# A change to a kernel

A Trainium2 kernel in raw Bass. Each change is traced through the code before it is run; then its result is given, and at the end why.

## The inputs

From the reference program:

~~~python
D_MODEL = 1024
BATCH = 1
SEQ = 1024
DEPTH = 1
GRID_W = 64
CTX_LEN = 256
HEAD_DIM = 64
A_HEADS = 8
A_KV_HEADS = 2
A_WINDOW = 128
A_BLOCK = 128
B_HEADS = 8
NA_MAX_KH = 8
NA_KW = 16
NA_ROW_BLOCK = 2
A_WIDTH = A_HEADS * HEAD_DIM
A_KV_WIDTH = A_KV_HEADS * HEAD_DIM
B_WIDTH = B_HEADS * HEAD_DIM
MIX_WIDTH = A_WIDTH + B_WIDTH
IN_COLS = A_WIDTH + 2 * A_KV_WIDTH + 3 * B_WIDTH
FFN_HIDDEN = -(-8 * D_MODEL // (3 * 256)) * 256
N_MOD = 6
ROPE_BASE = 10000.0
EPS = 1e-6
CHUNK = 64
N_MIXERS = 4
GLA_HEADS = 4
GLA_DK = (D_MODEL // 2) // GLA_HEADS
GLA_DV = D_MODEL // GLA_HEADS
GLA_GATE_RANK = 16
GLA_TAU = 16.0
GLA_IN = 2 * GLA_HEADS * GLA_DK + 2 * GLA_HEADS * GLA_DV + GLA_GATE_RANK
POOL_WINDOWS = (2, 4, 8, 16)
POOL_GROUPS = len(POOL_WINDOWS)
POOL_GW = D_MODEL // POOL_GROUPS
SSD_DINNER = 2 * D_MODEL
SSD_HEADDIM = 64
SSD_HEADS = SSD_DINNER // SSD_HEADDIM
SSD_GROUPS = 4
SSD_HPG = SSD_HEADS // SSD_GROUPS
SSD_STATE = 128
SSD_CONV = 4
SB_HEADS = 16
def setup_inputs(seed=0):
    out = dict(first_inputs(seed))
    for name, value in second_inputs(seed + 1).items():
        if name != "x":
            out[name + "_2"] = value
    return out
def setup_inputs(seed=0):
    import zlib
    import numpy as np
    out = dict(_drawn_inputs(seed))
    spreads = {}
    factors = {'norm1_g': 3.813,
     'qn_a': 8.0,
     'kn_a': 8.0,
     'sink_a': 8.0,
     'qn_b': 8.0,
     'kn_b': 8.0,
     'rpb_b': 8.0,
     'on_a': 3.027,
     'on_b': 3.03,
     'ffn_norm_w_2': 4.519,
     'final_norm_w_2': 2.851,
     'gla_norm_w_2': 5.305,
     'ffn_conv_b_2': 4.504}
    for name, (base, spread) in spreads.items():
        noise = np.random.default_rng([zlib.crc32(name.encode()), seed]).standard_normal(out[name].shape)
        drawn = base * np.exp(spread * noise) if base else spread * noise
        out[name] = __import__('jax').numpy.asarray(drawn.astype(out[name].dtype))
    for name, factor in factors.items():
        out[name] = (out[name] * factor).astype(out[name].dtype)
    return out
~~~

## The kernel

This version passes the check below. Parts that the changes do not touch are left out, as marked.

~~~python
from contextlib import ExitStack
import numpy as np
import concourse.bass as bass
from concourse import mybir
F = mybir.dt.float32
R = mybir.dt.float32r
BF = mybir.dt.bfloat16
ALU = mybir.AluOpType
ACT = mybir.ActivationFunctionType
AX = mybir.AxisListType.X
KB = 1024
BIG = 1.0e30
C_ID, C_ONE, C_BLK, C_PERM, C_SUF, C_DV, C_ML, C_MR = [128 * i for i in range(8)]
C_IND = 1024
C_EPS = 1026
C_N = 1032
# ... lines 17 to 23 stand in the diff
FIRST_BLOCKS = [(0, 0), (1, 0), (2, 0), (0, 1), (1, 1), (2, 1), (3, 0), (3, 1)]
NF = len(FIRST_BLOCKS)
ORDER = (1, 5, 2, 6, 7, 3, 4)
PART = {1: "b11", 2: "b21", 6: "t2", 7: "t3", 5: "t1", 3: "b22", 4: "t4"}
PROD = [None] * NF + [(q, p) for q in range(2, NPAIR) for p in ORDER]
AT = {_p: _t for _t, _p in enumerate(PROD)}
NP = len(PROD)
DNG = [4, 2, 4, 4, 4, 4]
GROUP = [_g for _g, _n in enumerate(DNG) for _ in range(_n)]
# ... lines 33 to 52 left out
    def mark(self, event):
        self.n += 1
        assert self.at.setdefault(event, self.n) == self.n, event
        return self.sem, 1
# ... lines 57 to 65 left out
class Slots:
    def __init__(self, n):
        self.n, self.i, self.of, self.back, self.held = n, 0, {}, [[] for _ in range(n)], None
    def take(self, e, name, *back):
# ... lines 70 to 73 left out
        for signal, event in self.back[j]:
            e.wait_ge(*signal(event))
# ... lines 76 to 90 left out
def slab_of(kind, m=0):
    return PLAN.index((kind, m))
def slab_src(T, s):
    kind, m = PLAN[s]
    return T["w_" + kind][m], 1024
def load_src(T, f, r):
# ... lines 97 to 99 left out
    k0, k = sum(DNG[:g]), DNG[g]
    return T["w_d" + f[1]][m][:, 128 * k0:128 * (k0 + k)], 128 * k
UNITS = [("k", 0, True)] + [("k", m, False) for m in range(4)] + [("q", m, True) for m in range(4)]
UNITS += [("v", m, False) for m in range(5)] + [("q", m, False) for m in range(4)]
NU = len(UNITS)
ROPED, VALUES = 8, 13
HEADS = []
for _p in range(4):
    HEADS += [("a", _p, _p), ("a", _p + 4, _p)]
for _p in range(4):
    HEADS += [("b", 2 * _p, _p + 4), ("b", 2 * _p + 1, _p + 4)]
B_START = [0, 0, 0, 128, 256, 384, 512, 512]
B_SIZE = [512, 512, 576, 576, 576, 576, 512, 512]
B_COL = [6 * 64, 4 * 64, 896, 896, 896, 896, 2 * 64, 0]
ITEMS = []
for _n, (_kind, _h, _p) in enumerate(HEADS):
    for _b in range(8):
        if _kind == "a":
            _b0, _b1 = max(_b - 1, 0), min(_b + 1, 7)
            ITEMS.append((_n, _kind, _h, _p, _b, 128 * _b0, 128 * (_b1 - _b0 + 1)))
        else:
            ITEMS.append((_n, _kind, _h, _p, _b, B_START[_b], B_SIZE[_b]))
NI = len(ITEMS)
def scan_steps(x):
    return [(x // 2, 8 * (x % 2) + c) for c in range(8)] if 0 <= x < 8 else []
LAST_HALF = [1 if 256 + _it[6] > 512 else 0 for _it in ITEMS]
HEAD_LOADS, _z = [], [0, 0]
for _n, (_kind, _h, _p) in enumerate(HEADS):
    _z[_n % 2] += 3 if _n < 2 or _kind == "b" else 1
    HEAD_LOADS.append(_z[_n % 2])
TT = {("nm", _k): _k % 3 for _k in range(8)}
def res_event(res, m, final=True):
    return (res, 1) if final and m == 7 else res
def build(nc, T, out):
# ... lines 134 to 137 left out
    vec = at("vec", o, [128, V_N], F); o += V_N * 4
    mv = at("mv", o, [128, M_N], F); o += M_N * 4
# ... lines 140 to 142 left out
    snk = at("snk", o, [128, 16], F); o += 64
# ... lines 144 to 156 left out
    AH = o
# ... lines 158 to 180 left out
    P_QB, P_KA, P_KB, P_V = U, U + 16 * KB, U + 21 * KB, U + 41 * KB
# ... lines 182 to 192 left out
    vv = at("vv", P_V, [128, 10, 640], F)
# ... lines 194 to 204 left out
    pt = at("pt", AH + 11 * KB, [128, 2, 2, 7, 128], R)
# ... lines 206 to 213 left out
    bt = [at(f"bt{z}", a, [128, 1472], F) for z, a in enumerate([AH + 46 * KB, AH + 52 * KB])]
# ... lines 215 to 249 left out
    with ExitStack() as ctx:
        S = [ctx.enter_context(nc.psum_tensor(f"S{i}", [128, 1024], F)) for i in range(3)]
# ... lines 252 to 254 left out
        def signal(name):
            signals.append(Signal(sem(name)))
            return signals[-1]
        def landing(name, n, per=1):
            return Landing([sem(f"{name}{i}") for i in range(n)], per)
        l_const, l_crow, l_cs, l_cb, l_sink = (landing("l_" + n, 1, k) for n, k in
                                               (("const", 3), ("crow", 2), ("cs", 1), ("cb", 1), ("sink", 1)))
        l_x, l_raw, l_mod, l_mr, l_bias = (landing("l_" + n, k) for n, k in
                                           (("x", 8), ("raw", 3), ("mod", 4), ("mr", 3), ("bias", 2)))
        s_head = [sem("l_head0"), sem("l_head1")]
        l_xt, l_spill, l_w2, l_out = landing("l_xt", 8), landing("l_spill", 1, 8), landing("l_w2", 1), landing("l_out", 1, 8)
        l_rf, l_hid, l_hl = landing("l_rf", 4), landing("l_hid", 2), landing("l_hl", 8)
        l_keep = landing("l_keep", 8)
        w_hi, w_lo = signal("w_hi"), signal("w_lo")
        made, summed, turned = signal("made"), signal("summed"), signal("turned")
        mod_made, roped = signal("mod_made"), signal("roped")
# ... lines 271 to 277 stand in the diff
        d_mod, d_mv, d_xr, d_hh, d_hl, d_ev = (signal("d_" + n) for n in ("mod", "mv", "xr", "hh", "hl", "ev"))
        d_nrm, d_rp, d_set, d_ot, d_nm, d_pl = (signal("d_" + n) for n in ("nrm", "rp", "set", "ot", "nm", "pl"))
        d_rdn, d_mr, d_k, d_osc, d_res, d_y = (signal("d_" + n) for n in ("rdn", "mr", "k", "osc", "res", "y"))
        d_mul, d_fh, d_gz, d_gt, d_kd, d_st = (signal("d_" + n) for n in ("mul", "fh", "gz", "gt", "kd", "st"))
        d_gn, d_tap, d_fin = signal("d_gn"), signal("d_tap"), signal("d_fin")
        a_cp, a_th, a_shift = signal("a_cp"), signal("a_th"), signal("a_shift")
        d_c, d_u, d_s, d_t, d_tl, p_tl = (signal(n) for n in ("d_c", "d_u", "d_s", "d_t", "d_tl", "p_tl"))
        p_xr, p_hl, p_rope, p_k, p_v = (signal("p_" + n) for n in ("xr", "hl", "rope", "k", "v"))
        p_out, p_osc, p_x2, p_fl, p_gsq = (signal("p_" + n) for n in ("out", "osc", "x2", "fl", "gsq"))
# ... lines 287 to 331 left out
        def unit_rs(u):
            return rsl if u == NU - 1 else rsq if u > VALUES else rs
        def unit_tile(u):
            kind, m, rope = UNITS[u]
            if kind == "q":
                return (qa if rope else qb)[:, m, :], 1024
            return (ka[:, :] if rope else kb[:, m, :]), 1280
        def tensor_program(e):
# ... lines 340 to 363 left out
            def gemm(name, w, ready, ready_lo, back, back_c=None, cx=None, fill=(), mm=128, mark=None):
# ... lines 365 to 368 left out
                for k in range(8):
# ... lines 370 to 375 left out
                    elif mark is not None:
# ... lines 377 to 426 left out
            e.wait_ge(*a_set("csl"))
# ... lines 428 to 444 left out
            e.wait_ge(*a_set("masks"))
            for n in range(12):
                e.matmul(S[1][:, 0:512], idb[:, :], mlb[:, :].unsqueeze(1).to_broadcast([128, 4, 128]), start=True, stop=True)
            def unit_sums(u, j=None):
                kind, m, rope = UNITS[u]
                if u == NU - 2:
                    SL.i = 0
                if kind == "v":
# ... lines 453 to 455 left out
                    e.wait_ge(*d_ev(u))
# ... lines 457 to 472 left out
            def unit_rope(u):
                kind, m, rope = UNITS[u]
                if not rope:
                    return
                dst = ka[:, :] if kind == "k" else qa[:, m, :]
# ... lines 478 to 481 left out
                e.matmul(S[j][:, 512:1024], pm, dst[:, 512:1024], start=True, stop=True).then_inc(*roped.mark(u))
# ... lines 483 to 513 left out
            def keep_warm(n):
                k = take_bank()
                e.wait_ge(*a_set("masks"))
# ... lines 517 to 524 left out
            def scores(i):
                n, kind, h, p, b, k0, L = ITEMS[i]
# ... lines 527 to 530 left out
                else:
                    e.wait_ge(*a_exp(i - 2))
                if i >= 6:
                    e.wait_ge(*a_out(i - 6))
# ... lines 535 to 542 left out
                D, Q = S[s], qs[z][:, 128 * b:128 * b + 128]
# ... lines 544 to 557 left out
            def turn_weights(i):
                n, kind, h, p, b, k0, L = ITEMS[i]
                nt = (256 + L + 127) // 128
                e.wait_ge(*a_exp(i))
# ... lines 562 to 570 left out
            def weigh(i):
                n, kind, h, p, b, k0, L = ITEMS[i]
# ... lines 573 to 584 left out
            for i in range(NI + 4):
# ... lines 586 to 590 left out
                else:
                    if i < NI + 2:
                        e.wait_ge(*a_exp(i - 2))
                    e.wait_ge(*a_out(i - 6))
# ... lines 595 to 605 left out
            def turn_out(k):
# ... lines 607 to 610 left out
                for half in range(2):
                    if k:
                        ML.take(e, ("turn", k, half), (a_hh, ("out", k, half)), (d_hl, ("out", k, half)))
                    dst = turned_out(k, half)
# ... lines 615 to 841 left out
        def scalar_program(e):
            def split_hi(w):
# ... lines 844 to 849 left out
                elif w >= 2:
                    e.wait_ge(*made(w - 2))
                if w == FIRST["out"]:
                    e.wait_ge(*d_nm(NI - 1))
                e.activation(flat(wh[:, w % 2, :, :])[:, 0:n], raw[:, w % 3, 0:n], ACT.Copy).then_inc(*w_hi.mark(w))
            e.wait_ge(*l_const(0))
            e.activation(csl[:, :], csl[:, :], ACT.Silu).then_inc(*a_set.mark("csl"))
            e.activation(idb[:, :], ID, ACT.Copy)
            e.activation(mlb[:, :], cst[:, C_ML:C_ML + 128], ACT.Copy)
            e.activation(mrb[:, :], cst[:, C_MR:C_MR + 128], ACT.Copy).then_inc(*a_set.mark("masks"))
            for k in range(8):
                if k == 1:
                    e.wait_ge(*l_crow(0))
                    e.activation(flat(crow[:, :, :]), flat(crow[:, :, :]), ACT.Silu).then_inc(*a_set.mark("crow"))
# ... lines 864 to 872 left out
            e.activation(rs[:, :], rs[:, :], ACT.Exp, scale=-0.5).then_inc(*a_rs.mark("ms"))
            split_hi(0)
            split_hi(1)
            for k in range(8):
                xk = xw[:, k, :]
                e.wait_ge(*d_xr(k))
                e.activation(xk[:, 0:1024], xk[:, 0:1024], ACT.Identity, bias=mv[:, M_MOD + k:M_MOD + k + 1]).then_inc(*a_aff.mark(k))
                e.activation(xk[:, 1024:1280], xk[:, 1024:1280], ACT.Identity,
                             bias=mv[:, M_CMOD + k:M_CMOD + k + 1]).then_inc(*a_aff.mark(("c", k)))
                e.wait_ge(*a_aff(k))
                e.activation(hh[:, k, :], xk[:, 0:1024], ACT.Copy).then_inc(*a_hh.mark(("in", k)))
                e.wait_ge(*a_aff(("c", k)))
                e.activation(hch[:, k, :], xk[:, 1024:1280], ACT.Copy).then_inc(*a_hh.mark(("inc", k)))
            def unit_norm(u):
                kind, m, rope = UNITS[u]
                j = SL.of["sum", u]
                if kind == "v":
# ... lines 890 to 893 left out
                    e.activation(vv[:, 0:8, c:c + 128], S[j][:, :].rearrange("p (a b) -> p a b", b=128), ACT.Copy)
                    e.activation(vv[:, 8:10, c:c + 128], M[jc][:, 0:256].rearrange("p (a b) -> p a b", b=128), ACT.Copy).then_inc(*a_vv.mark(u))
                    return
                dst, w = unit_tile(u)
                e.wait_ge(*d_ev(u))
# ... lines 899 to 903 left out
                e.activation(sq[:, 0:w], dst[:, 0:w], ACT.Square).then_inc(*a_sq.mark(u))
                if u == NU - 1:
# ... lines 906 to 911 left out
                rs = unit_rs(u)
# ... lines 913 to 919 left out
                e.activation(rs[:, 0:w], rs[:, 0:w], ACT.Exp, scale=-0.5).then_inc(*a_rs.mark(u))
# ... lines 921 to 924 left out
            e.activation(cb[:, :], cb[:, :], ACT.Silu).then_inc(*a_set.mark("cb"))
            for s in range(2, NU):
                if s == NU - 1:
                    e.wait_ge(*made(NU - 2))
                    e.wait_ge(*p_rope(ROPED))
                    e.activation(qs[0][0:64, :], qa[0:64, 0, :], ACT.Copy).then_inc(*a_k.mark(("q", 0)))
                    e.activation(kh[0][0:64, :], ka[0:64, :], ACT.Copy).then_inc(*a_k.mark(("k", 0)))
                unit_norm(s - 1)
                if s + 2 < NU:
                    split_hi(s + 2)
                if s == VALUES:
                    e.wait_ge(*a_vv(VALUES - 1))
                    e.wait_ge(*p_rope(ROPED))
                    for n in range(2):
                        e.activation(vh[:, n, :, 0:64], vv[:, :, 64 * n:64 * n + 64], ACT.Copy).then_inc(*a_k.mark(("v", n)))
            e.wait_ge(*l_sink(0))
            e.activation(snk[:, 8:16], snk[:, 0:8], ACT.Copy, scale=-1.0).then_inc(*a_set.mark("sink"))
            unit_norm(NU - 1)
# ... lines 943 to 947 left out
                    e.wait_ge(*a_osq(("sq", c - 1)))
                else:
                    e.wait_ge(*d_set("ii"))
                e.activation(osq[:, :], (oa, ob)[n][:, b, :], ACT.Square, accum_out=oss[:, c:c + 1]).then_inc(*a_osq.mark(("sq", c)))
            def out_ln(n):
                o8 = slice(8 * n, 8 * n + 8)
                e.wait_ge(*a_osq(("sq", 8 * n + 7)))
                e.activation(ors[:, o8], oss[:, o8], ACT.Ln, bias=EPS, scale=1.0 / 512).then_inc(*a_osq.mark(("ln", n)))
            def out_exp(n):
                o8 = slice(8 * n, 8 * n + 8)
# ... lines 958 to 968 stand in the diff
                        c = 8 * (n % 4) + b - 3
                        e.wait_ge(*a_exp(i - 4))
                        e.activation(dsn[:, c:c + 4], nmx[:, c:c + 4], ACT.Exp, bias=snk[:, h:h + 1]).then_inc(*a_sink.mark((n, b // 4)))
                if 1 <= i <= NI:
                    k0, L = ITEMS[i - 1][5:]
                    nt = (256 + L + 127) // 128
                    for half in range(1 + LAST_HALF[i - 1]):
                        x = min(4, nt - 4 * half)
                        k = BANK[i - 1, half]
                        src = S[2][:, 512 * k:512 * k + 128 * x]
                        e.wait_ge(*turned((i - 1, half)))
                        if i >= 3:
                            e.wait_ge(*weighed(i - 3))
                        e.activation(flat(pt[:, (i - 1) % 2, 0, 4 * half:4 * half + x, :]), src, ACT.Copy).then_inc(*a_pt.mark((i - 1, half)))
                if i < NI:
                    n, kind, h, p, b, k0, L = ITEMS[i]
                    c, w = b + 8 * (n % 4), 256 + L
# ... lines 986 to 991 stand in the diff
                        e.wait_ge(*summed(NU - 1))
                        e.activation(rsl[:, :], S[SL.of["sum", NU - 1]][:, :], ACT.Copy).then_inc(*a_ln.mark(NU - 1))
                if i >= 4:
                    n, kind, h, p, b, k0, L = ITEMS[i - 4]
                    e.wait_ge(*joined(i - 4))
                    if i == 4:
                        e.wait_ge(*d_nrm(NU - 2))
                    e.activation((oa if kind == "a" else ob)[:, b, 64 * h:64 * h + 64], S[i % 2][:, 960:1024],
                                 ACT.Copy).then_inc(*a_out.mark(i - 4))
                if 68 <= i < 76:
                    out_square(0, i - 68, (7, 1) if i == 68 else None)
                if i == 76:
                    out_ln(0)
                    e.wait_ge(*a_ln(NU - 1))
# ... lines 1006 to 1008 left out
                    e.activation(rsl[:, :], rsl[:, :], ACT.Exp, scale=-0.5).then_inc(*a_rs.mark(NU - 1))
                if i == NI:
# ... lines 1011 to 1013 left out
                if i == NI + 2:
# ... lines 1015 to 1017 left out
            def turn_out(k):
                g = vec[:, V_ONA + k:V_ONA + k + 1]
                for half in range(2):
                    e.wait_ge(*turned(("out", k, half)))
                    e.activation(hh[:, k, HALF[half]], turned_out(k, half), ACT.Copy, scale=g).then_inc(*a_hh.mark(("out", k, half)))
# ... lines 1023 to 1036 left out
            def rstd(tag, dst):
                j = SL.of[tag]
                for c, r in enumerate(HALF):
                    e.wait_ge(*summed((tag, c)))
                    e.activation(dst[:, r], S[j][:, r], ACT.Ln, bias=EPS).then_inc(*a_ln.mark((tag, c)))
                for c, r in enumerate(HALF):
                    e.wait_ge(*a_ln((tag, c)))
                    e.activation(dst[:, r], dst[:, r], ACT.Exp, scale=-0.5).then_inc(*a_rs.mark((tag, c)))
            def normed(tag):
                rstd(tag, rs2)
                for c, r in enumerate(HALF):
                    e.wait_ge(*d_y((tag, 0, c)))
                    e.activation(hh[:, 0, r], tt_[:, TT[tag, 0], r], ACT.Copy).then_inc(*a_hh.mark((tag, 0) if c else (tag, 0, 0)))
                for k in range(1, 8):
                    e.wait_ge(*d_y((tag, k)))
                    e.activation(hh[:, k, :], tt_[:, TT[tag, k], :], ACT.Copy).then_inc(*a_hh.mark((tag, k)))
# ... lines 1053 to 1063 left out
            def block_hi(f, w0, n):
# ... lines 1065 to 1069 left out
                elif n >= 2:
                    e.wait_ge(*made(w0 + (6 if n < 4 else 7)))
                x = block_src(f, n)
                e.activation(flat(wbh[wslot(f, n)][:, :, :])[:, 0:x.shape[1]], x, ACT.Copy).then_inc(*w_hi.mark((f, n)))
# ... lines 1074 to 1083 left out
            def part_hi(f, part, j):
# ... lines 1085 to 1089 left out
                e.activation(th[part][:, j, :], src, ACT.Copy).then_inc(*a_th.mark((f, part, j)))
            def keep(f, t):
# ... lines 1092 to 1096 left out
                e.activation(cp1[:, q % 2, :], quarter(q, p), ACT.Copy).then_inc(*a_cp.mark((f, q)))
# ... lines 1098 to 1101 left out
            def tap(q, s):
# ... lines 1103 to 1109 left out
                e.activation(buf[:, s, :], ub[:, 2 * (q % 2) + s, 2:1026], ACT.Identity, scale=vec[:, V_CW + 88 + n:V_CW + 89 + n],
                             bias=vec[:, V_CB + n:V_CB + n + 1]).then_inc(*a_tap.mark(("f2", q, s)))
# ... lines 1112 to 1115 left out
            def after(f, w0, t):
# ... lines 1117 to 1121 left out
                if f == "f1" and q % 2 == 0:
                    if p == 6:
                        gate(q, 11)
                    elif p == 3:
# ... lines 1126 to 1136 left out
            def ffn(f, w0, tag, shift, out_tag):
# ... lines 1138 to 1163 left out
                for s in range(3):
                    n = FIRST_BLOCKS.index((s, 1))
                    e.wait_ge(*made((f, n)))
                    if f == "f2":
                        e.activation(ub[:, s, 2:1026], S[s][:, :], ACT.Copy).then_inc(*a_ub.mark((f, s)))
# ... lines 1169 to 1175 left out
                if f == "f2":
# ... lines 1177 to 1179 left out
                    for h in range(2):
                        e.activation(ub[:, 3, 2 + 512 * h:514 + 512 * h], M[h][:, :], ACT.Copy).then_inc(*a_ub.mark((f, 3, h)))
# ... lines 1182 to 1191 left out
                for g, m in DOWN:
                    t = down_at(g, m)
                    block_hi(f, w0, t + RING)
                    if g == len(DNG) - 1:
                        square(out_tag, m, (f, t))
                        if out_tag == "out" and m < 7:
                            e.wait_ge(*a_sq((out_tag, m)))
                            e.activation(xt[:, m, :], xt[:, m, :], ACT.Copy, scale=vec[:, V_FIN + m:V_FIN + m + 1]).then_inc(*a_y.mark((out_tag, m)))
            ending("f1", w0, "n2", "out")
            ffn("f1", w0, "n2", mv[:, M_MOD + 24:M_MOD + 32], "nm")
            split_hi(FIRST["gl"])
            split_hi(FIRST["gl"] + 1)
            normed("nm")
            def turn_kv(w):
                kind, m = PLAN[w]
                if kind == "gv":
# ... lines 1208 to 1210 left out
                    e.activation(vo[:, m // 2, :, 128 * (m % 2):128 * (m % 2) + 128],
                                 S[SL.of["turn", w]][:, :].rearrange("p (a b) -> p a b", b=128), ACT.Copy).then_inc(*a_v.mark(m))
            jd, jg = SL.of["decay"], ML.of["ends"]
            Z, Dm = S[jd][:, 0:512], S[jd][:, 512:1024]
            def decay(i):
# ... lines 1216 to 1218 left out
                e.activation(ge[:, :], ge[:, :], ACT.Exp, scale=-1.0).then_inc(*a_gate.mark(("exp", i)))
                e.wait_ge(*a_gate(("exp", i)))
# ... lines 1221 to 1244 left out
            def head_norm(h):
# ... lines 1246 to 1251 left out
                e.activation(grs[:, :], grs[:, :], ACT.Exp, scale=-0.5).then_inc(*a_rs.mark(("hs", h)))
            lag = []
            def read_out():
                h, c = lag.pop(0)
                if c % 8 == 7:
# ... lines 1257 to 1260 left out
                    e.activation(go_[:, h % 2, :, x:x + 512], S[SL.of["o", h, c // 8]][:, :].rearrange("p (a b) -> p a b", b=512),
                                 ACT.Copy).then_inc(*a_o.mark((h, c // 8)))
                    if c == 15:
                        head_squares(h)
            def scan(x):
                for k in range(8):
# ... lines 1267 to 1270 left out
                    elif x == 8 and k < 3 and lag:
# ... lines 1272 to 1274 left out
            for m in range(4):
# ... lines 1276 to 1279 left out
                e.activation(gq[:, m, :], S[SL.of[w]][:, :], ACT.Copy, scale=float(128 ** -0.5)).then_inc(*a_q.mark(m))
            def form(k):
# ... lines 1282 to 1284 left out
                e.activation(hh[:, k, :], vo_part(k), ACT.Copy).then_inc(*a_hh.mark(("go", k)))
# ... lines 1286 to 1295 left out
                e.activation(gt2[:, m % 2, :], S[SL.of[w]][:, :], ACT.Silu).then_inc(*a_gate.mark(m))
                split_hi(w + 2)
            form(7)
            w0 = FIRST["go"]
            split_hi(w0 + 2)
            split_hi(w0 + 3)
            ending("f2", w0, "nf", "go")
            ffn("f2", w0, "nf", None, "out")
            rstd("out", rs3)
# ... lines 1305 to 1311 stand in the diff
                if n == 0:
                    e.wait_ge(*a_set("crow"))
                for i in range(2):
                    c = (M_RAW, M_CMOD)[i] + NPM + n
                    if last is not None:
                        e.wait_ge(*d_mod(last))
                    last = (n, i)
                    e.tensor_tensor_reduce(mjk[:, :], mtl[:, n, :], crow[:, i, :], 1.0, 0.0, ALU.mult, ALU.add,
                                           mv[:, c:c + 1]).then_inc(*d_mod.mark(last))
            mp = M[ML.of["mod"]][:, 0:2 * NPM].rearrange("p (m c) -> p c m", c=2)
            e.wait_ge(*d_mod(last))
            e.tensor_tensor(mv[:, M_MOD + NPM:M_MOD + 16], mv[:, M_RAW + NPM:M_RAW + 16], vec[:, V_BMOD + NPM:V_BMOD + 16], ALU.add)
            e.tensor_tensor(mv[:, M_CMOD + NPM:M_CMOD + 16], mv[:, M_CMOD + NPM:M_CMOD + 16], vec[:, V_BMOD + NPM:V_BMOD + 16], ALU.add)
            e.wait_ge(*mod_made(NPM - 1))
            e.tensor_tensor(mv[:, M_MOD:M_MOD + NPM], mp[:, 0, :], vec[:, V_BMOD:V_BMOD + NPM], ALU.add)
            e.tensor_tensor(mv[:, M_CMOD:M_CMOD + NPM], mp[:, 1, :], vec[:, V_BMOD:V_BMOD + NPM], ALU.add).then_inc(*d_mv.mark("cmod"))
            e.wait_ge(*d_mv("cmod"))
            e.scalar_tensor_tensor(mv[:, M_G1:M_G1 + 8], mv[:, M_MOD + 8:M_MOD + 16], 1.0, vec[:, V_N1:V_N1 + 8],
                                   ALU.add, ALU.mult).then_inc(*d_mv.mark("g1"))
            e.wait_ge(*d_mv("g1"))
            e.scalar_tensor_tensor(mv[:, M_GC:M_GC + 8], mv[:, M_CMOD + 8:M_CMOD + 16], 1.0, vec[:, V_N1:V_N1 + 8],
                                   ALU.add, ALU.mult).then_inc(*d_mv.mark("gc"))
            e.wait_ge(*d_mv("gc"))
            e.wait_ge(*a_rs("ms"))
            def scaled(k):
                xk = xw[:, k, :]
                e.scalar_tensor_tensor(xk[:, 0:1024], xk[:, 0:1024], mv[:, M_G1 + k:M_G1 + k + 1], rs[:, 0:1024], ALU.mult, ALU.mult)
                e.scalar_tensor_tensor(xk[:, 1024:1280], xk[:, 1024:1280], mv[:, M_GC + k:M_GC + k + 1], rs[:, 1024:1280],
                                       ALU.mult, ALU.mult).then_inc(*d_xr.mark(k))
# ... lines 1341 to 1349 left out
            def unit_take(u):
                kind, m, rope = UNITS[u]
                e.wait_ge(*made(u))
                if kind == "v":
# ... lines 1354 to 1356 left out
                    elif m == 1:
# ... lines 1358 to 1362 left out
                if kind != "q":
                    e.tensor_copy(d[:, 1024:1280], M[ML.of[u]][:, 0:256]).then_inc(*d_ev.mark(("c", u)))
                e.tensor_copy(d[:, 0:1024], S[SL.of[u]][:, :]).then_inc(*d_ev.mark(u))
            def unit_norm(u):
                kind, m, rope = UNITS[u]
                if kind == "v":
                    return
                dst, w = unit_tile(u)
                if kind == "k":
                    g = vec[:, V_KA:V_KA + 1] if rope else vec[:, V_KB:V_KB + 1]
                else:
# ... lines 1374 to 1379 stand in the diff
                    return
                e.wait_ge(*roped(u))
                if u == 0:
                    e.wait_ge(*l_cs(0))
                else:
                    e.wait_ge(*p_rope(max(v for v in range(u) if UNITS[v][2])))
                e.tensor_tensor(rp[:, :], S[SL.of["rope", u]][:, :], cs[:, 1, :], ALU.mult).then_inc(*d_rp.mark(u))
            def mod_rows(s):
                for n in range(4 * s - 4, 4 * s):
                    r, c = mr[:, n % 3, :], M_RAW + 16 + n
                    e.wait_ge(*l_mr(n))
                    if n == 0:
                        e.wait_ge(*a_set("cb"))
                    else:
                        e.wait_ge(*d_mr(n - 1))
                    e.tensor_tensor_reduce(r, r, cb[:, :], 1.0, 0.0, ALU.mult, ALU.add, mv[:, c:c + 1]).then_inc(*d_mr.mark(n))
# ... lines 1396 to 1399 left out
            for s in range(2, NU):
                if s >= 3:
                    unit_rope(s - 3)
                if s < NU - 1:
                    unit_norm(s - 1)
                if s == NU - 1:
                    e.wait_ge(*a_k(("q", 0)))
                    e.tensor_tensor(qx[0:64, :], qa[0:64, 0, :], qs[0][0:64, :].bitcast(F), ALU.subtract).then_inc(*d_k.mark(("q", 0)))
                    e.wait_ge(*a_k(("k", 0)))
                    e.wait_ge(*w_lo(NU - 1))
# ... lines 1410 to 1414 left out
            def mod_rest():
                e.wait_ge(*d_mr(31))
                e.tensor_tensor(mv[:, M_MOD + 16:M_MOD + 48], mv[:, M_RAW + 16:M_RAW + 48], vec[:, V_BMOD + 16:V_BMOD + 48],
                                ALU.add).then_inc(*d_mv.mark("mod"))
                e.wait_ge(*d_mv("mod"))
                e.scalar_tensor_tensor(mv[:, M_G2:M_G2 + 8], mv[:, M_MOD + 32:M_MOD + 40], 1.0, vec[:, V_N2:V_N2 + 8],
                                       ALU.add, ALU.mult).then_inc(*d_mv.mark("g2"))
            def take_out(i):
                n, kind, h, p, b, k0, L = ITEMS[i]
                if b % 4 == 3:
# ... lines 1425 to 1429 left out
                    else:
                        e.wait_ge(*a_exp(i))
                    if n >= 4:
                        e.wait_ge(*p_out((n - 4, half)))
                    e.reciprocal(rdn[:, c:c + 4], den[:, c:c + 4]).then_inc(*d_rdn.mark((n, half)))
            for i in range(NI + 4):
                if i >= 4:
                    take_out(i - 4)
                if i < NI:
                    n, kind, h, p, b, k0, L = ITEMS[i]
                    c, w, D = b + 8 * (n % 4), 256 + L, S[i % 2]
                    nm = nmx[:, c:c + 1]
# ... lines 1442 to 1448 stand in the diff
                            e.wait_ge(*a_set("sink"))
                        e.tensor_scalar(nm, nm, snk[:, 8 + h:9 + h], None, ALU.min).then_inc(*d_nm.mark(i))
                    else:
# ... lines 1452 to 1459 stand in the diff
                    if i == 1:
                        e.tensor_tensor(ii[:, :], cst[:, C_ID:C_ID + 64], cst[:, C_ID + 64:C_ID + 128], ALU.add).then_inc(*d_set.mark("ii"))
                    if i == 8:
                        mod_rest()
                    if i == 80:
                        unit_norm(NU - 1)
                if 1 <= i <= NI:
                    k0, L = ITEMS[i - 1][5:]
                    nt = (256 + L + 127) // 128
                    for half in range(1 + LAST_HALF[i - 1]):
# ... lines 1470 to 1472 left out
                        hi, lo = (flat(pt[:, (i - 1) % 2, y, 4 * half:4 * half + x, :]) for y in (0, 1))
                        e.wait_ge(*a_pt((i - 1, half)))
                        e.tensor_tensor(lo, src, hi.bitcast(F), ALU.subtract).then_inc(*d_pl.mark((i - 1, half)))
                if 2 <= i < NI + 2:
# ... lines 1477 to 1479 left out
                    e.tensor_reduce(ot[:, i % 2, :], M[i % 2][:, 0:256].rearrange("p (a b) -> p b a", b=128), AX, ALU.add).then_inc(*d_ot.mark(i - 2))
            def turn_out(k):
                g = vec[:, V_ONA + k:V_ONA + k + 1]
                for half, r in enumerate(HALF):
                    e.wait_ge(*a_hh(("out", k, half)))
                    e.scalar_tensor_tensor(hl[:, k, r], turned_out(k, half), g, hh[:, k, r].bitcast(F),
                                           ALU.mult, ALU.subtract).then_inc(*d_hl.mark(("out", k, half)))
            def weight_sums(f, q, parts):
                a, b = rf[2 * q % 4], rf[(2 * q + 1) % 4]
                a11, a12, a21, a22 = a[:, 0:512], a[:, 512:1024], b[:, 0:512], b[:, 512:1024]
                for p in parts:
# ... lines 1491 to 1496 left out
                    elif p == 7:
                        e.wait_ge(*d_s((f, q, 5)))
                        i = e.tensor_tensor(a21, a11, a21, ALU.subtract)
                    elif p == 6:
# ... lines 1501 to 1508 left out
            def residual(m, w, res, gate, halves):
                j = SL.of[w]
                for c, r in enumerate(HALF if halves else (slice(0, 1024),)):
                    e.wait_ge(*made(("half", w) if halves and c == 0 else w))
                    x = xt[:, m, r]
                    if gate is not None:
                        i = e.scalar_tensor_tensor(x, S[j][:, r], gate, x, ALU.mult, ALU.add)
# ... lines 1516 to 1518 left out
            def normed(tag, gain):
                def scaled(k):
                    if k == 0:
                        for c, r in enumerate(HALF):
                            e.wait_ge(*a_rs((tag, c)))
                            e.scalar_tensor_tensor(tt_[:, TT[tag, 0], r], xt[:, 0, r], gain[:, 0:1], rs2[:, r],
                                                   ALU.mult, ALU.mult).then_inc(*d_y.mark((tag, 0, c)))
# ... lines 1526 to 1528 left out
                    e.scalar_tensor_tensor(tt_[:, TT[tag, k], :], xt[:, k, :], gain[:, k:k + 1], rs2[:, :],
                                           ALU.mult, ALU.mult).then_inc(*d_y.mark((tag, k)))
# ... lines 1531 to 1541 left out
            for b in (0, 2, 3, 4, 6, 7):
                e.tensor_scalar(ob[:, b, :], ob[:, b, :], ors[:, 8 + b:9 + b], None, ALU.mult).then_inc(*d_osc.mark((1, b)))
# ... lines 1544 to 1546 left out
            e.wait_ge(*d_mv("g2"))
            for m in range(8):
                e.wait_ge(*l_xt(m))
                residual(m, w0 + m, ("out", m), mv[:, M_MOD + 16 + m:M_MOD + 17 + m], m == 7)
            def part_sums(f, tag, gain, shifted):
                def scaled(k):
                    e.wait_ge(*l_keep(k + (8 if f == "f2" else 0)))
                    if k == 0:
                        for c, r in enumerate(HALF):
                            e.wait_ge(*a_rs((tag, c)))
                            e.scalar_tensor_tensor(xt[:, 0, r], xt[:, 0, r], gain[:, 0:1], rs2[:, r],
                                                   ALU.mult, ALU.mult).then_inc(*d_y.mark((tag, 0, c)))
                        return
                    e.scalar_tensor_tensor(xt[:, k, :], xt[:, k, :], gain[:, k:k + 1], rs2[:, :],
                                           ALU.mult, ALU.mult).then_inc(*d_y.mark((tag, k)))
# ... lines 1562 to 1612 left out
            def after_f1(t):
# ... lines 1614 to 1624 left out
                if c is not None and q % 2:
                    e.wait_ge(*d_c(("f1", q, c)))
                    e.wait_ge(*a_act(("f1", q - 1, c)))
                    e.tensor_tensor(pr[:, s, r], pr[:, s, r], sg[:, s, r], ALU.mult).then_inc(*d_mul.mark(("f1", q, c)))
            def taps(q, s):
                n, buf = 2 * (q // 2) + s + (22 if q % 2 else 0), tv if q % 2 else tg
                e.wait_ge(*a_tap(("f2", q, s)))
                for i in range(2):
# ... lines 1633 to 1635 left out
                    e.scalar_tensor_tensor(buf[:, s, :], ub[:, 2 * (q % 2) + s, 1 - i:1025 - i], vec[:, c:c + 1], buf[:, s, :],
                                           ALU.mult, ALU.add).then_inc(*d_tap.mark(("f2", q, s, i)))
                if q % 2:
                    e.wait_ge(*d_tap(("f2", q, s, 1)))
                    e.wait_ge(*a_act(("f2", q - 1, s)))
                    e.tensor_tensor(tv[:, s, :], tv[:, s, :], tg[:, s, :], ALU.mult).then_inc(*d_mul.mark(("f2", q, s)))
# ... lines 1642 to 1652 left out
            def ffn(f, dn, tag, gain, gate):
# ... lines 1654 to 1662 left out
                if f == "f1":
                    e.wait_ge(*made((f, FIRST_BLOCKS.index((2, 1)))))
                    e.wait_ge(*a_act((f, 0)))
                    e.tensor_tensor(pr[:, 0, :], S[2][:, :], sg[:, 0, :], ALU.mult).then_inc(*d_mul.mark((f, 1, 0)))
# ... lines 1667 to 1669 left out
                if f == "f1":
                    e.wait_ge(*made((f, FIRST_BLOCKS.index((3, 1)))))
                    e.wait_ge(*a_act((f, 1)))
                    for h, r in enumerate(HALF):
                        e.tensor_tensor(pr[:, 1, r], M[h][:, :], sg[:, 1, r], ALU.mult).then_inc(*d_mul.mark((f, 1, 1, h)))
# ... lines 1675 to 1713 left out
            def turn_kv(w):
                kind, m = PLAN[w]
                if kind == "gk":
# ... lines 1717 to 1719 left out
                    e.tensor_tensor(d, S[SL.of["turn", w]][:, :].rearrange("p (a b) -> p a b", b=128), d, ALU.mult).then_inc(*d_kd.mark(m))
# ... lines 1721 to 1748 left out
            def head_norm(h):
                e.wait_ge(*a_rs(("hs", h)))
                for d in range(2):
                    g = vec[:, V_GLN + 2 * h + d:V_GLN + 2 * h + d + 1]
                    e.scalar_tensor_tensor(vo_part(2 * h + d), go_[:, h % 2, d, :], g, grs[:, :],
                                           ALU.mult, ALU.mult).then_inc(*d_gn.mark(2 * h + d))
# ... lines 1755 to 1764 left out
            for m in range(8):
# ... lines 1766 to 1773 left out
                e.tensor_tensor(vo_part(m), vo_part(m), gt2[:, m % 2, :], ALU.mult).then_inc(*d_mul.mark(("gr", m)))
# ... lines 1775 to 1783 left out
            for k in range(7):
                e.tensor_tensor(xt[:, k, :], xt[:, k, :], rs3[:, :], ALU.mult).then_inc(*d_fin.mark(k))
        def gpsimd_program(e):
# ... lines 1787 to 1795 left out
            def unit_rope(u):
                kind, m, rope = UNITS[u]
# ... lines 1798 to 1803 left out
                e.tensor_tensor(x, x, cs[:, 0, :], ALU.mult).then_inc(*p_rope.mark(("c", u)))
# ... lines 1805 to 1809 left out
            for s in range(2, NU):
# ... lines 1811 to 1814 left out
                if s == VALUES + 1:
                    for n in range(2):
                        e.wait_ge(*a_k(("v", n)))
                        e.tensor_tensor(vh[:, n, :, 64:128], vv[:, :, 64 * n:64 * n + 64], vh[:, n, :, 0:64].bitcast(F),
                                        ALU.subtract).then_inc(*p_v.mark(n))
            def head_in(n):
# ... lines 1821 to 1823 left out
                if n == 1:
                    e.wait_ge(*made(NU - 1))
                    e.wait_ge(*p_rope(ROPED))
                else:
                    e.wait_ge(*scored(8 * (n - 2) + 7))
                    i = 8 * (n - 1) - 1
                    e.wait_ge(*p_out((ITEMS[i - 4][0], ITEMS[i - 4][4] // 4)))
                    if 79 <= i < 111:
                        e.wait_ge(*p_osc((0, (i - 79) // 4)))
                if kind == "b" and n in (8, 14):
                    e.wait_ge(*d_nrm(NU - 2 if n == 8 else NU - 1))
# ... lines 1835 to 1844 left out
            def value_in(n):
# ... lines 1846 to 1848 left out
                if n == 8:
                    e.wait_ge(*a_vv(VALUES))
# ... lines 1851 to 1854 left out
            for i in range(NI + 4):
                if i >= 4:
                    n, kind, h, p, b, k0, L = ITEMS[i - 4]
                    if b % 4 == 3:
                        c = 8 * (n % 4) + b - 3
                        dst = (oa if kind == "a" else ob)[:, b - 3:b + 1, 64 * h:64 * h + 64]
# ... lines 1861 to 1989 left out
        def sync_program(e):
# ... lines 1991 to 2054 left out
            for i in range(NI):
                n, kind, h, p, b, k0, L = ITEMS[i]
# ... lines 2057 to 2260 left out
def layout(i):
# ... lines 2262 to 2302 left out
    q, k, vv, r, gl = np.split(g, np.cumsum([512, 512, 1024, 1024]), axis=1)
# ... lines 2304 to 2328 left out
~~~

## The check

Each version is built for the chip and then run in the instruction-level simulator with its race detector on. The run must end, and the outputs must be finite and agree with the reference within bounds. A version can fail by a data race, a semaphore race, a deadlock, NaN or inf, wrong values, a read of memory that it has not written, or a refusal by the build. The simulator fills memory that was never written with NaN and refuses most reads of bytes that still belong to an earlier tile.

## Change 1, to the kernel above

~~~diff
--- before.py
+++ after.py
@@ -17,7 +17,7 @@
 V_BMOD, V_N1, V_QA, V_KA, V_QB, V_KB, V_ONA, V_ONB = 0, 48, 56, 57, 58, 59, 60, 64
 V_N2, V_MIX, V_FFN, V_FIN, V_GLN, V_CW, V_CB = 68, 76, 84, 92, 100, 108, 240
 V_N = 288
-M_MOD, M_CMOD, M_G1, M_GC, M_QA, M_QB, M_G2, M_RAW = 0, 48, 64, 72, 80, 81, 82, 96
+M_MOD, M_CMOD, M_G1, M_GC, M_QA, M_QB, M_G2, M_KB, M_RAW = 0, 48, 64, 72, 80, 81, 82, 90, 96
 M_N = 144
 NPM = 8
 NPAIR, NSLAB, NHID = 22, 44, 22
@@ -271,7 +271,7 @@
         scored, weighed, joined, swung = signal("scored"), signal("weighed"), signal("joined"), signal("swung")
         gated, held_g, kv_made, o_made = signal("gated"), signal("held_g"), signal("kv_made"), signal("o_made")
         a_set, a_sq, a_ln, a_rs, a_aff = (signal("a_" + n) for n in ("set", "sq", "ln", "rs", "aff"))
-        a_vv, a_k, a_exp, a_pt, a_out, a_bt = (signal("a_" + n) for n in ("vv", "k", "exp", "pt", "out", "bt"))
+        a_vv, a_k, a_exp, a_pt, a_out, a_col = (signal("a_" + n) for n in ("vv", "k", "exp", "pt", "out", "col"))
         a_sink, a_osq, a_hh, a_act = (signal("a_" + n) for n in ("sink", "osq", "hh", "act"))
         a_gate, a_gd, a_v, a_q, a_o, a_gsq = (signal("a_" + n) for n in ("gate", "gd", "v", "q", "o", "gsq"))
         a_ub, a_tap, a_y = signal("a_ub"), signal("a_tap"), signal("a_y")
@@ -958,11 +958,6 @@
                 e.wait_ge(*a_osq(("ln", n)))
                 e.activation(ors[:, o8], ors[:, o8], ACT.Exp, scale=-0.5).then_inc(*a_osq.mark(("r", n)))
             for i in range(NI + 4):
-                if i < NI:
-                    n, kind, h, p, b, k0, L = ITEMS[i]
-                    if kind == "b" and b == 0:
-                        e.wait_ge(*l_bias(h))
-                        e.activation(bt[h % 2][:, :], bt[h % 2][:, :], ACT.Copy, scale=-1.0).then_inc(*a_bt.mark(h))
                 if i >= 4:
                     n, kind, h, p, b, k0, L = ITEMS[i - 4]
                     if kind == "a" and b % 4 == 3:
@@ -986,6 +981,9 @@
                     e.wait_ge(*d_nm(i))
                     if i >= 3:
                         e.wait_ge(*turned((i - 3, LAST_HALF[i - 3])))
+                    if b >= 6 and n < 7:
+                        g = 8 + HEADS[n + 1][1]
+                        e.activation(S[i % 2][:, 640:641], snk[:, g:g + 1], ACT.Copy).then_inc(*a_col.mark((n + 1, i % 2)))
                     e.activation(pp[:, i % 3, 0:w], S[i % 2][:, 0:w], ACT.Exp, bias=nmx[:, c:c + 1], scale=-1.0,
                                  accum_out=den[:, c:c + 1]).then_inc(*a_exp.mark(i))
                     if i == 0:
@@ -1305,7 +1303,8 @@
         def vector_program(e):
             e.wait_ge(*l_const(0))
             e.tensor_scalar(mv[:, M_QA:M_QA + 1], vec[:, V_QA:V_QA + 1], -0.125, None, ALU.mult)
-            e.tensor_scalar(mv[:, M_QB:M_QB + 1], vec[:, V_QB:V_QB + 1], -0.125, None, ALU.mult).then_inc(*d_mv.mark("qg"))
+            e.tensor_scalar(mv[:, M_QB:M_QB + 1], vec[:, V_QB:V_QB + 1], -0.125, None, ALU.mult)
+            e.tensor_scalar(mv[:, M_KB:M_KB + 1], vec[:, V_KB:V_KB + 1], -1.0, None, ALU.mult).then_inc(*d_mv.mark("qg"))
             last = None
             for n in range(16 - NPM):
                 e.wait_ge(*l_row(n))
@@ -1374,6 +1373,9 @@
                     g = mv[:, M_QA:M_QA + 1] if rope else mv[:, M_QB:M_QB + 1]
                 e.wait_ge(*a_rs(u))
                 e.wait_ge(*d_ev(u))
+                if kind == "k" and not rope:
+                    e.scalar_tensor_tensor(dst[:, 1024:1280], dst[:, 1024:1280], g, unit_rs(u)[:, 1024:1280], ALU.mult, ALU.mult)
+                    g, w = mv[:, M_KB:M_KB + 1], 1024
                 e.scalar_tensor_tensor(dst[:, 0:w], dst[:, 0:w], g, unit_rs(u)[:, 0:w], ALU.mult, ALU.mult).then_inc(*d_nrm.mark(u))
             def unit_rope(u):
                 if not UNITS[u][2]:
@@ -1442,7 +1444,11 @@
                     e.wait_ge(*scored(i))
                     if n >= 4:
                         e.wait_ge(*d_rdn((n - 4, b // 4)))
-                    if kind == "a":
+                    if kind == "a" and w == 640 and n > 0:
+                        if b == 1:
+                            e.wait_ge(*a_col((n, 1)))
+                        e.tensor_reduce(nm, D[:, 0:641], AX, ALU.min).then_inc(*d_nm.mark(i))
+                    elif kind == "a":
                         e.tensor_reduce(nm, D[:, 0:w], AX, ALU.min).then_inc(*d_nm.mark(("r", i)))
                         e.wait_ge(*d_nm(("r", i)))
                         if i == 0:
@@ -1452,8 +1458,8 @@
                         e.tensor_reduce(nm, D[:, 0:256], AX, ALU.min).then_inc(*d_nm.mark(("r", i)))
                         e.wait_ge(*d_nm(("r", i)))
                         if b == 0:
-                            e.wait_ge(*a_bt(h))
-                        e.tensor_tensor_reduce(D[:, 256:w], D[:, 256:w], bt[h % 2][:, B_COL[b]:B_COL[b] + L], 1.0, nm,
+                            e.wait_ge(*l_bias(h))
+                        e.tensor_tensor_reduce(D[:, 256:w], D[:, 256:w], bt[h % 2][:, B_COL[b]:B_COL[b] + L], -1.0, nm,
                                                ALU.add, ALU.min, nm).then_inc(*d_nm.mark(i))
                     if i == 0:
                         e.memset(pp[:, :, 832:896], 0.0).then_inc(*d_set.mark("pad"))
~~~

### Trace

**1. The diff, hunk by hunk.**
- Constants: new `M_KB` = 90 in `mv`.
- Semaphores: `a_bt` becomes `a_col`.
- Scalar loop, top: the in-place negation of `bt[h % 2]`, its `l_bias(h)` wait and the `a_bt` mark are removed.
- Scalar loop, before the exp: at `b >= 6 and n < 7`, `S[i % 2][:, 640:641]` receives `snk[:, g:g + 1]`, marking `a_col((n + 1, i % 2))`.
- Vector start: `mv[:, 90:91]` = -1 × the `V_KB` gain; the "qg" mark moves onto it.
- Vector `unit_norm`: unroped keys are scaled in two pieces, 1024:1280 by `g` and 0:1024 by `M_KB`.
- Vector minima, kind a: 640-wide items of heads n > 0 reduce `D[:, 0:641]`.
- Vector minima, kind b: waits `l_bias(h)`, and the scale goes from 1.0 to -1.0.

**2. `M_KB`.** `M_G2` holds 82..89 and `M_RAW` starts at 96, so column 90 is free within `M_N` = 144. Is it ordered before `unit_norm` reads it? Its write carries `d_mv.mark("qg")`, count 1. "cmod" is count 2, and the same engine runs `e.wait_ge(*d_mv("cmod"))` long before unit 1. A wait for 2 needs the first increment too. The M_QA and M_QB writes come earlier in the Vector FIFO than the marked one.

**3. Split key scaling.** UNITS u = 1..4 are the unroped keys, with `unit_tile` giving `kb[:, m, :]`, width 1280. First instruction: columns 1024:1280, gain `vec[V_KB]`, `rs[:, 1024:1280]`. Second: columns 0:1024, gain -`V_KB`. The two write disjoint columns, so neither reads the other's result. `a_rs(u)` and `d_ev(u)` are waited before both, and `d_ev(("c", u))` is marked earlier on this engine. `d_nrm(u)` sits on the second; the Trainium skill states that VectorE is strict FIFO, and `scaled(k)` uses the same pair form with one increment. The roped key, u = 0, keeps width 1280 and its plain gain. Operands are fp32 SBUF with a [128, 1] scalar, a legal form already in the line below.

**4. Sign for kind b.** Query gain is `M_QB` = -0.125 × gain, unchanged. Context keys keep their sign, so `D[:, 0:256]` is still -score, and the plain min over it is right. Are columns 0:256 the context? Item width is `256 + L`, the bias covers only `D[:, 256:w]`, and `xw[:, k, 1024:1280]` is scaled by the context modulation `M_GC`, so the unnegated part matches. Image columns now hold +score, `bt` holds +bias, and (score + bias) × -1 is the old -score - bias. This takes the scale as applied after op0, as the positional order suggests; the Trainium skill does not say. The running min starts from `nm`, and the `("r", i)` wait still precedes it. Then exp of `nmx - D` is as before. Negation is exact, so rounding does not move.

**5. Waits lost with the removed negation.** The block supplied `l_bias(h)` on Scalar and `a_bt(h)` to Vector. Vector is now the only printed reader of `bt`, and it waits `l_bias(h)` itself at b = 0. b = 1..7 follow in program order. Could the next DMA into `bt[h % 2]` meet this wait on a shared semaphore? Its guard is in left-out lines; to protect the old kernel's Vector reads through b = 7 it had to follow those reads, which come after the new wait. No Scalar write to `bt` remains to be ordered.

**6. Column 640: who writes and who reads.** Eight items per head make `i % 2 == b % 2`. Head 0: i = 6 writes `S[0]` column 640, i = 7 writes `S[1]`, both with -sink of head 1: `g = 8 + HEADS[n + 1][1]`, matching the old `snk[:, 8 + h]`. Head 1: b = 0 (w = 512) takes the old path; b = 1 waits `a_col((1, 1))` and reads `S[1]`; b = 2 reads `S[0]`. Does b = 2 lack a wait? `a_col` counts upward and (1, 0) is marked before (1, 1), so the b = 1 wait covers both. Last writes: n = 6 at i = 54, 55; last read: n = 7, b = 6 at i = 62. b heads start at i = 64 and may overwrite it.

**7. Write after read.** At b = 6 of head n, Vector reads `S[0]` column 640 with that head's sink, then Scalar replaces it. Scalar has just run `e.wait_ge(*d_nm(i))`, and `d_nm(i)` is on the 641-wide reduce. At b = 7, `S[1]` was last read at b = 5, an earlier `d_nm`. Closed both ways.

**8. Does the column survive?** Kind a scores are 512 or 640 wide, thus columns 0:640; the join result sits in 960:1024. A starting matmul in the second bank clears bits and leaves unwritten bytes with their data, by the Trainium skill's account of PSUM; only TensorE accumulation consults the bits. Turned weights use `S[2]`. No printed matmul names column 640 in this span.

**9. Bank conflict with TensorE.** Column 640 is in bank two of `S[i % 2]`. For b = 6 the exp directly behind it reads bank two as well (512:640), in the same interval from `d_nm(i)` to `a_exp(i)`. For b = 7, w = 512, so the access to bank two in that interval is new. Scores of i + 2 wait `a_exp(i)`, behind the write in Scalar's FIFO. The join of item i - 4 into `S[i % 2][:, 960:1024]` is left out; at interior b it had to stay clear of this interval since reduce and exp read that bank, and no printed line makes that depend on b. No fault can be shown there.

**10. Other new operands.** Scalar reads `snk[:, 8:16]`, its own write. Vector waited `a_set("sink")` at i = 0 before `d_nm(0)`, and Scalar waits later `d_nm` values, so it is ordered. The PSUM write is fp32, legal. Deadlock: Vector at item 8n + 1 waits for Scalar's step 8n - 1, which needs only Vector's earlier `d_nm(8n - 1)`. The new path omits `("r", i)`, whose only printed waiter is the old path. `den`, `dsn` and `nmx` values are unchanged.

**11. Weighing.** Each new value reproduces the old one. The riskiest access is the Scalar write to column 640 at b = 7, bounded by `e.wait_ge(*d_nm(i))` before it and `a_exp(i)` after it, with the join placement unseen. The scale's position in `tensor_tensor_reduce` is the second risk. The forecast is a pass.

Verdict before the run: it passes the check (chance of passing: 80 in 100).

### Result

The version passed the check. It also gave the right result on a Trainium2 chip.

## Why change 1 passed

A near version failed with a data race:

~~~text
PsumBankConflict: PSUM bank conflict (core 0): Activation WRITE(S1) and the earlier PE WRITE(S1) both use PSUM bank 3, partitions 0-31, and nothing orders them: the earlier instruction is PE instruction #1306 and engine Activation is only synchronized with PE instructions through #1293.
Prior Instruction I-1710 :  PE Matmult out=[dt.float32@S1_set+512:[[1024, 128], [1, 128]]] in=[dt.bfloat16@mrb_54_set:[[128, 128], [1, 128]], dt.bfloat16@idb_52_set:[[128, 128], [1, 128]]] start_tensor_calc=False stop_tensor_calc=True tile_size=(128, 128) tile_position=(0, 0)  update:S[scored]++1
[cut]
~~~

From that version to this one:

~~~diff
--- before.py
+++ after.py
@@ -958,11 +958,4 @@
                 e.wait_ge(*a_osq(("ln", n)))
                 e.activation(ors[:, o8], ors[:, o8], ACT.Exp, scale=-0.5).then_inc(*a_osq.mark(("r", n)))
-            def sink_column(n):
-                h = HEADS[n][1]
-                e.activation(S[0][:, 640:641], snk[:, 8 + h:9 + h], ACT.Copy)
-                e.activation(S[1][:, 640:641], snk[:, 8 + h:9 + h], ACT.Copy).then_inc(*a_col.mark(n))
-            e.wait_ge(*d_ev(NU - 1))
-            e.wait_ge(*a_set("sink"))
-            sink_column(0)
             for i in range(NI + 4):
                 if i >= 4:
@@ -989,8 +982,9 @@
                     if i >= 3:
                         e.wait_ge(*turned((i - 3, LAST_HALF[i - 3])))
+                    if b >= 6 and n < 7:
+                        g = 8 + HEADS[n + 1][1]
+                        e.activation(S[i % 2][:, 640:641], snk[:, g:g + 1], ACT.Copy).then_inc(*a_col.mark((n + 1, i % 2)))
                     e.activation(pp[:, i % 3, 0:w], S[i % 2][:, 0:w], ACT.Exp, bias=nmx[:, c:c + 1], scale=-1.0,
                                  accum_out=den[:, c:c + 1]).then_inc(*a_exp.mark(i))
-                    if b == 7 and n < 7:
-                        sink_column(n + 1)
                     if i == 0:
                         e.wait_ge(*summed(NU - 1))
@@ -1451,7 +1445,7 @@
                     if n >= 4:
                         e.wait_ge(*d_rdn((n - 4, b // 4)))
-                    if kind == "a" and w == 640:
+                    if kind == "a" and w == 640 and n > 0:
                         if b == 1:
-                            e.wait_ge(*a_col(n))
+                            e.wait_ge(*a_col((n, 1)))
                         e.tensor_reduce(nm, D[:, 0:641], AX, ALU.min).then_inc(*d_nm.mark(i))
                     elif kind == "a":
~~~

The easiest place to break was the Scalar write to `S[i % 2][:, 640:641]`, because TensorE refills that bank. In this version `e.wait_ge(*d_nm(i))` stands before it, so item i's scores are finished and reduced. The exp that marks `a_exp(i)` stands behind it on the same engine, and `scores` waits `e.wait_ge(*a_exp(i - 2))`, so item i + 2 cannot write the bank until that exp completes. The code supplies this order. The PSUM page supplies the rule: two engines may not touch one bank and quadrant at once, even at different columns.

The near version wrote outside that window. `sink_column(0)` ran before the loop behind only `d_ev(NU - 1)` and `a_set("sink")`. `sink_column(n + 1)` ran after the exp of b = 7, when `a_exp(i)` may already have released S[1], and it also wrote S[0], which belonged to the next item.

The message names an Activation write to S1 against the PE matmul at `S1_set+512` that increments `scored`. That width fits a b = 1 item, such as item 1 after `sink_column(0)` or item 9 after the loop call. The counts pin it to the early call: #1293 is the last matmul that `d_ev(NU - 1)` proves, and #1306 is item 1's last score matmul. The three hunks remove the early call, move the write ahead of the exp, and exempt head 0 with `n > 0`.

The trace in hindsight. The forecast was right. Steps 7 and 9 decided it, with `d_nm(i)` before the write and `a_exp(i)` after it. Step 7 is false for one head: "At b = 6 of head n, Vector reads `S[0]` column 640" does not hold for head 0, where `n > 0` sends Vector to the 0:640 reduce. There the write replaces nothing that was read, so the conclusion stands. Step 10's "needs only Vector's earlier `d_nm(8n - 1)`" is too narrow, because Scalar's step also waits `turned` and `weighed` of earlier items before the write. No deadlock follows: Vector has already waited `scored(8n + 1)`, whose scores wait `a_exp(8n - 1)`, and that mark stands behind the column write. The other numbers recount correctly: writes at i = 6, 7 up to 54, 55, last read at i = 62, Bias heads from i = 64. Step 9's join placement and step 5's bias-load guard rested on left-out lines, and step 4's scale order was a guess from argument position. The pass settles all three for the simulator, and the correct chip result agrees with the values.

To carry over. When one engine adds a small write to a PSUM bank that TensorE refills in turn, check that the write sits after the wait for the bank's last fill and before the instruction whose semaphore releases the bank, even if the columns differ.
